# A change to a kernel

A Trainium2 kernel in Tile. Each change is traced through the code before it is run; then its result is given, and at the end why.

## The inputs

From the reference program:

~~~python
D_MODEL = 1024
BATCH = 1
SEQ = 2048
DEPTH = 1
GLA_HEADS = 4
GLA_DK = 64
GLA_DV = 128
GLA_QK_WIDTH = GLA_HEADS * GLA_DK
GLA_WIDTH = GLA_HEADS * GLA_DV
GATE_RANK = 16
GATE_NORMALIZER = 16.0
CHUNK = 64
CONV_WIDTH = D_MODEL // 2
CONV_GROUPS = 8
CONV_K = 3
MIX_WIDTH = GLA_WIDTH + CONV_WIDTH
D_FF = int(math.ceil(8 * D_MODEL / 3 / 256) * 256)
NORM_EPS = 1e-6
COL_Q = GLA_QK_WIDTH
COL_K = GLA_QK_WIDTH
COL_V = GLA_WIDTH
COL_G = GLA_WIDTH
COL_A = GATE_RANK
COL_CB = CONV_WIDTH
COL_CC = CONV_WIDTH
COL_CH = CONV_WIDTH
IN_COLS = COL_Q + COL_K + COL_V + COL_G + COL_A + COL_CB + COL_CC + COL_CH
kernel_name = "hymba_gla_shortconv_block"
_drawn_inputs = setup_inputs
def setup_inputs(seed: int = 0) -> dict:
    key = jax.random.key(seed)
    ks = jax.random.split(key, 16)
    f32 = jnp.float32
    n = lambda k, shape, scale: (jax.random.normal(k, shape, f32) * scale)
    return {
        "x": n(ks[0], (BATCH, SEQ, D_MODEL), 1.0),
        "norm1_g": 1.0 + n(ks[1], (DEPTH, D_MODEL), 0.02),
        "w_in": n(ks[2], (DEPTH, D_MODEL, IN_COLS), D_MODEL ** -0.5),
        "w_gate_up": n(ks[3], (DEPTH, GATE_RANK, GLA_QK_WIDTH), GATE_RANK ** -0.5),
        "b_gate": n(ks[4], (DEPTH, GLA_QK_WIDTH), 0.01),
        "gla_norm_g": 1.0 + n(ks[5], (DEPTH, GLA_DV), 0.02),
        "conv_w": n(ks[6], (DEPTH, CONV_K, CONV_WIDTH), CONV_K ** -0.5),
        "w_out": n(ks[7], (DEPTH, MIX_WIDTH, D_MODEL), MIX_WIDTH ** -0.5),
        "norm2_g": 1.0 + n(ks[8], (DEPTH, D_MODEL), 0.02),
        "w_ffn_gate": n(ks[9], (DEPTH, D_MODEL, D_FF), D_MODEL ** -0.5),
        "w_ffn_up": n(ks[10], (DEPTH, D_MODEL, D_FF), D_MODEL ** -0.5),
        "w_ffn_down": n(ks[11], (DEPTH, D_FF, D_MODEL), D_FF ** -0.5),
        "norm_f_g": 1.0 + n(ks[12], (D_MODEL,), 0.02),
    }
def setup_inputs(seed=0):
    import zlib
    import numpy as np
    out = dict(_drawn_inputs(seed))
    spreads = {}
    factors = {'b_gate': 8.0, 'gla_norm_g': 6.834, 'norm2_g': 4.98, 'norm_f_g': 2.887}
    for name, (base, spread) in spreads.items():
        noise = np.random.default_rng([zlib.crc32(name.encode()), seed]).standard_normal(out[name].shape)
        drawn = base * np.exp(spread * noise) if base else spread * noise
        out[name] = __import__('jax').numpy.asarray(drawn.astype(out[name].dtype))
    for name, factor in factors.items():
        out[name] = (out[name] * factor).astype(out[name].dtype)
    return out
~~~

## The kernel

This version passes the check below. Parts that the changes do not touch are left out, as marked.

~~~python
from contextlib import ExitStack
from collections import deque
from itertools import chain
import concourse.bass as bass
import concourse.tile as tile
from concourse import mybir
from concourse._compat import with_exitstack
from concourse.masks import make_identity
F32 = mybir.dt.float32
F32R = mybir.dt.float32r
U32 = mybir.dt.uint32
I32 = mybir.dt.int32
AF = mybir.ActivationFunctionType
ALU = mybir.AluOpType
PSUM = bass.MemoryType.PSUM
DRAM = bass.MemoryType.DRAM
P = 128
D = 1024
SEQ = 2048
PB = 512
NB = SEQ // PB
KD = D // P
PT = PB // P
HEADS = 4
DFF = 2816
NF = DFF // P
GROUPS = (0, 2, 5, 8)
LAST_GROUP = GROUPS[-1]
EARLY = 7
EPS = 1e-6
PRODUCTS = [
    ("A11", "B11"), ("S1", "T1"), ("S2", "T2"), ("A12", "B21"),
    ("S3", "T3"), ("S4", "B22"), ("A22", "T4"),
]
LATER = ("B21", "T3", "B22", "T4")
WHOLE = ("T3", "B22", "T4")
C_G1, C_G2, C_GF, C_BG, C_GN, C_CW = 0, 8, 16, 24, 26, 27
N_SMALL = 39
@with_exitstack
def tile_hymba_block(ctx, tc, x, xt, win, wa, wgu, wout, wffn, wdown, wdown_first, small, out):
    nc = tc.nc
    act, dve, pool, pe = nc.scalar, nc.vector, nc.gpsimd, nc.tensor
    def pool_of(name, bufs, **kw):
        return ctx.enter_context(tc.tile_pool(name=name, bufs=bufs, **kw))
    const = pool_of("const", 1)
    opp = pool_of("opp", 28)
    rawp = pool_of("rawp", 2)
    wqp = pool_of("wqp", 4)
# ... lines 49 to 51 left out
    dram = pool_of("dram", 1, space=DRAM)
    mixing = ExitStack()
    mixer = mixing.enter_context(tc.tile_pool(name="mixer", bufs=1))
    mtiny = mixing.enter_context(tc.tile_pool(name="mtiny", bufs=2))
    bx = [mixing.enter_context(tc.tile_pool(name="bx", bufs=11)), None]
    ident = const.tile([P, P], F32, name="ident")
    make_identity(nc, ident)
    ones = const.tile([P, P], F32, name="ones")
    dve.memset(ones[:], 1.0)
    mask = mixer.tile([P, 2, P], F32, name="mask")
    dve.memset(mask[:], 1.0)
    pool.affine_select(
        out=mask[:], in_=mask[:], compare_op=ALU.is_ge, fill=0.0, base=0,
        pattern=[[0, 2], [1, P]], channel_multiplier=-1,
    )
    one_t = ones[:, 0:1]
    eps = const.tile([P, 1], F32, name="eps")
    dve.memset(eps[:], EPS)
    sml = const.tile([P, N_SMALL], F32, name="sml")
    nc.sync.dma_start(sml[:], small)
    wgu_sb = mixer.tile([64, 256], F32, name="wgu_sb")
    wa_sb = mixer.tile([P, 23 * 32], F32R, name="wa_sb")
    dve.memset(wa_sb[:].bitcast(F32), 0.0)
    scores = mixer.tile([P, HEADS, P], F32, name="scores")
    dve.memset(scores[:], 0.0)
    carry = mixer.tile([P, HEADS, P], F32, name="carry")
    dve.memset(carry[:], 0.0)
    state = [mixer.tile([P, P], F32, name=f"state{i}") for i in range(2)]
    halo = mixer.tile([P, 4, 2], F32, name="halo")
    dve.memset(halo[:], 0.0)
    def scratch(name, n):
        return [
            [dram.tile([P, PB], F32, name=f"{name}{b}_{i}") for i in range(n)] for b in range(NB)
        ]
    def made_ahead(name, n):
        return dram.tile([P, PB] if n in WHOLE else [P, 2, PB], F32, name=name)
    s_kq, s_d, s_v, s_g = scratch("sk", 4), scratch("sd", 2), scratch("sv", 4), scratch("sg", 4)
    s_x1 = scratch("sx", KD)
    s_mix = [[dram.tile([P, 2, PB], F32, name=f"sm{b}_{k}") for k in range(4)] for b in range(NB)]
    s_gla = [dram.tile([P, HEADS, 2, PB], F32, name=f"sgla{b}") for b in range(NB)]
# ... lines 92 to 98 left out
        ]
        for half in range(2)
    ]
    s_h2 = {n: [dram.tile([P, PB], F32, name=f"sf{n}_{k}") for k in range(4)] for n in LATER}
    s_h2p = {
        n: [made_ahead(f"sh{n}_{k}", n) for k in range(4)] for _, n in PRODUCTS
    }
    s_h1 = {
        n: [made_ahead(f"si{n}_{k}", n) for k in range(4)] for _, n in PRODUCTS
    }
    def col(c):
        return sml[:, c : c + 1]
    def bank(name="mm"):
        return ps.tile([P, PB], F32, name=name, tag="mm")
    def tt(name):
        return tp.tile([P, PB], F32, name=name, tag="t")
    def bt(name, shape=(P, PB)):
        return bx[0].tile(list(shape), F32, name=name, tag="b")
    def load(dst, src):
        return nc.sync.dma_start(dst, src)
    def store(dst, src):
        return nc.sync.dma_start(dst, src)
    last_hi, last_lo, raw_loads = [], [], []
    second_weights = []
    def split(src, hi, lo):
        last_hi[:] = [act.activation(hi, src, AF.Copy)]
        last_lo[:] = [dve.tensor_tensor(lo, src, hi.bitcast(F32), ALU.subtract)]
        return last_lo[0]
    def rsqrt(y, v, l, y0):
        act.activation(l, v, AF.Ln)
        act.activation(y0, l, AF.Exp, scale=-0.5)
        newton(y, v, l, y0)
    def newton(y, v, l, y0):
        dve.tensor_tensor(l, y0, y0, ALU.mult)
        dve.scalar_tensor_tensor(l, l, -0.5, v, ALU.mult, ALU.mult)
        dve.scalar_tensor_tensor(y, l, 1.5, y0, ALU.add, ALU.mult)
    def column_rstd(ssq, n, rb=None):
        rb = ssq if rb is None else rb
        tot = bank("tot")
        pe.matmul(tot[:], ones[:], ssq[:], start=True, stop=True)
        finish_rstd(rb, tot, n)
        return rb
    def psum_rstd(ssq, n):
        tot, rb = bank("tot"), bank("rb_ps")
        pe.matmul(tot[:], ones[:], ssq[:], start=True, stop=True)
        finish_rstd(ssq, tot, n, rb)
        return rb
    def position_rstd(n, *sums, into=()):
        s, rb = bank("rs"), bank("rb_ps")
        tot, v, l = [s[:, i * PT : (i + 1) * PT] for i in range(3)]
        y = tiny.tile([P, PT], F32, name="py", tag="py")[:]
        for t in range(PT):
            for i, ssq in enumerate(sums):
                pe.matmul(
                    tot[:, t : t + 1], ssq[:, t * P : (t + 1) * P], one_t, start=i == 0,
                    stop=i == len(sums) - 1,
                )
        dve.tensor_scalar(v, tot, 1.0 / n, EPS, ALU.mult, ALU.add)
        li = l.bitcast(I32)
        dve.tensor_scalar(li, v.bitcast(I32), 1, None, ALU.arith_shift_right)
        dve.tensor_scalar(y.bitcast(I32), li, -1, 0x5F3759DF, ALU.mult, ALU.add)
        for _ in range(3):
            dve.tensor_tensor(l, v, y, ALU.mult)
            dve.scalar_tensor_tensor(l, l, -0.5, y, ALU.mult, ALU.mult)
            dve.scalar_tensor_tensor(y, l, 1.5, y, ALU.add, ALU.mult)
        rep = bt("rep", (P, PT, P))
        last_rep[:] = [
# ... lines 166 to 172 left out
    def finish_rstd(v, tot, n, rb=None):
        l, y0 = bt("l"), bt("y0")
        act.activation(l[:], tot[:], AF.Ln, bias=eps[:], scale=1.0 / n)
        act.activation(y0[:], l[:], AF.Exp, scale=-0.5)
        dve.tensor_scalar(v[:], tot[:], 1.0 / n, EPS, ALU.mult, ALU.add)
        newton((v if rb is None else rb)[:], v[:], l[:], y0[:])
    background = []
    pace, ahead, hurry = [0], [], []
    def step():
        while background:
            try:
                next(background[0])
                return
            except StopIteration:
                background.pop(0)
    def tick():
        pace[0] += 1
        if pace[0] % 2 == 0 or hurry:
            step()
        elif ahead and pace[0] % 4 == 1:
            next(ahead[0], None)
    def unhurried():
        hurry.clear()
        yield
    def pause(n):
        for _ in range(n):
            yield
    def drain_background(until=lambda: False):
        while background and not until():
            step()
    def split_op(src):
        o = opp.tile([P, 2, PB], F32R, name="op", tag="op")
        split(src, o[:, 0, :], o[:, 1, :])
        return o
    def no_operands():
        return {b: [] for _, b in PRODUCTS}
    def combine(src, g, rb, put):
        order = [kj for k in range(4) for kj in ((k, 0), (k, 1), (k + 4, 1), (k + 4, 0))]
        ahead = deque()
        def fetch():
            if order:
                k, j = order.pop(0)
                h = bt("h")
                load(h[:], src(k, j))
                ahead.append((k, j, h))
        def quad():
            k, j, h = ahead.popleft()
            fetch()
            return scaled(col(g + k), rb[j], h)
        fetch()
        fetch()
        for k in range(4):
# ... lines 225 to 227 left out
            b12, t1 = quad(), bt("t1")
            pool.tensor_tensor(t1[:], b12[:], b11[:], ALU.subtract)
            put("T1", k, t1)
            yield
            b22 = quad()
            pool.tensor_tensor(t1[:], b22[:], t1[:], ALU.subtract)
            put("T2", k, t1)
            yield
            pool.tensor_tensor(b12[:], b22[:], b12[:], ALU.subtract)
            put("T3", k, b12)
            yield
            b21 = quad()
            put("B21", k, b21)
            yield
            pool.tensor_tensor(t1[:], b21[:], t1[:], ALU.subtract)
            put("T4", k, t1)
            yield
            put("B22", k, b22)
            yield
    def build_first(quad, w):
        ops = {b: [] for _, b in PRODUCTS}
        h, o = {}, {}
        quarters = ("A11", "A12"), ("A21", "A22")
        los = []
        for j in range(2):
            for r in range(2):
                o[r, j] = bank()
            for k in range(KD):
                with ExitStack() as stack:
                    if len(los) > 1:
                        stack.enter_context(tc.issue_after(los[-2].ins))
                    h[k, j] = quad(k, j)
                x = opp.tile([P, 2, PB], F32R, name="op", tag="op")
                los.append(split(h[k, j][:], x[:, 0, :], x[:, 1, :]))
                if j == 0 and k >= PT:
                    row_squares(1, k - PT)
                name = ("B11", "B12")[j] if k < 4 else ("B21", "B22")[j]
                ops.setdefault(name, []).append(x)
                c = slice(k % 4 * P, (k % 4 + 1) * P)
                for r in range(2):
                    q = w[quarters[r][k // 4]]
                    pe.matmul(o[r, j][:], q[:, 0, c], x[:, 0, :], start=k == 0, stop=False)
                    pe.matmul(o[r, j][:], q[:, 0, c], x[:, 1, :], start=False, stop=False)
                    pe.matmul(o[r, j][:], q[:, 1, c], x[:, 0, :], start=False, stop=k == KD - 1)
            if j == 0:
                rbs[1] = rows_rstd(squares[1])
        def differences(wanted):
            for n, y, a, b in (
                ("T1", (0, 0), (0, 1), (0, 0)), ("T2", (0, 0), (4, 1), (0, 0)),
                ("T3", (0, 1), (4, 1), (0, 1)), ("T4", (0, 0), (4, 0), (0, 0)),
            ):
                for k in range(4 if n in wanted else 0):
                    yy, aa, bb = [h[k + dk, j] for dk, j in (y, a, b)]
                    with tc.issue_after(los[-1].ins):
                        pool.tensor_tensor(yy[:], aa[:], bb[:], ALU.subtract)
                    with tc.issue_after(second_weights[0].ins):
                        ops[n].append(split_op(yy[:]))
        return ops, [(r, j, o[r, j], True) for j in range(2) for r in range(2)], differences
    def plain_unit(src, ops, differences):
        raw = raw_weights(src)
        us, columns = [], (("B11", "B21"), ("B12", "B22"))
        w = [weight_quarter(raw[:, i, :]) for i in (0, 1, 3, 2)]
        second_weights[:] = last_lo
        differences(("T1", "T2", "T3"))
        for r in range(2):
            for j in range(2):
                o = bank()
                for i, n in enumerate(columns[j]):
                    for k in range(4):
                        product_step(o, w[2 * r + i], ops[n], k, i == 0)
                    tick()
                us.append((r, j, settled(o, True), False))
        return us
    halves = []
    def weight_quarter(src):
        n = src.shape[-1]
        if halves:
            h = halves.pop()
        else:
            h = wqp.tile([P, 2, PB], F32R, name="wq", tag="wq")
            if n == PB // 2:
                halves.append(h[:, :, n:])
            h = h[:, :, 0:n]
        split(src, h[:, 0, :], h[:, 1, :])
        return h
    def raw_weights(src):
        n = src.shape[-1]
        raw = rawp.tile([P, 4 * PB], F32, name="raw", tag="raw")[:, 0 : 4 * n]
        raw = raw.rearrange("p (a n) -> p a n", a=4)
        raw_loads.append(load(raw, src))
        return raw
    def unit_weights(src, raw=None):
        raw = raw_weights(src) if raw is None else raw
        n = src.shape[-1]
        a11, a12, a22, a21 = [raw[:, i, :] for i in range(4)]
        s1 = rawp.tile([P, PB], F32, name="s1", tag="s1", bufs=1)[:, 0:n]
        w = {"A11": weight_quarter(a11)}
        pool.tensor_tensor(s1, a21, a22, ALU.add)
        pool.tensor_tensor(a21, a11, a21, ALU.subtract)
        pool.tensor_tensor(a11, s1, a11, ALU.subtract)
        w["S1"] = weight_quarter(s1)
        w["S2"] = weight_quarter(a11)
        w["A12"] = weight_quarter(a12)
        w["S3"] = weight_quarter(a21)
        pool.tensor_tensor(a12, a12, a11, ALU.subtract)
        w["S4"] = weight_quarter(a12)
        w["A22"] = weight_quarter(a22)
        halves.clear()
        return w
    def product_step(o, w, op, k, first):
        n = len(op)
        c = slice(k * P, (k + 1) * P)
        wh, wl = w[:, 0, c], w[:, 1, c]
        xh, xl = op[k][:, 0, :], op[k][:, 1, :]
        pe.matmul(o[:], wh, xh, start=first and k == 0, stop=False, skip_group_check=True)
        pe.matmul(o[:], wh, xl, start=False, stop=False, skip_group_check=True)
        return pe.matmul(o[:], wl, xh, start=False, stop=k == n - 1, skip_group_check=True)
    def unit(src, ops, into=None, onto=None, raw=None):
        w = unit_weights(src, raw)
        def mul(i, o=None):
            first = o is None
            o = bank() if first else o
            n, m = PRODUCTS[i]
            for k in range(len(ops[m])):
                product_step(o, w[n], ops[m], k, first)
            tick()
            return o
        def plus(t, o):
            dve.tensor_tensor(t[:], o[:], t[:], ALU.add)
            return t
        def copied(name, o, at):
            if onto is not None:
                return plus(onto[at], o)
            t = tt(name) if into is None else into[at]
            act.activation(t[:], o[:], AF.Copy)
            return t
        oa = mul(0)
        c11 = copied("c11", oa, (0, 0))
        ob = mul(1)
        c22 = copied("c22", ob, (1, 1))
        mul(2, oa)
        c12 = copied("c12", oa, (0, 1))
        plus(c11, mul(3))
        mul(4, oa)
        plus(c22, oa)
        mul(5, ob)
        plus(c12, ob)
        mul(6, oa)
        if into is not None or onto is not None:
            copied("c21", oa, (1, 0))
        return [(0, 0, c11, False), (1, 1, c22, False), (0, 1, c12, False), (1, 0, oa, True)]
    def settled(c, in_psum):
        if not in_psum:
            return c
        s = tt("c11")
        act.activation(s[:], c[:], AF.Copy)
        return s
    last_silu = []
    def silu(c, in_psum):
        s = tt("sg") if in_psum else c
        last_silu[:] = [act.activation(s[:], c[:], AF.Silu)]
        return s
    def row_stats(b):
        ssq = mtiny.tile([P, PT, 2], F32, name="ssq", tag="ssq")
        def fetch(t):
            xs = [bt("xn") for _ in range(2)]
            for e, xn in enumerate(xs):
                r0 = b * PB + t * P
                with tc.issue_after(second_weights[0].ins):
                    load(xn[:], x[r0 : r0 + P, e * PB : (e + 1) * PB])
            return xs
        nxt = fetch(0)
        yield
        for t in range(PT):
            xs = nxt
            if t + 1 < PT:
                nxt = fetch(t + 1)
            for e, xn in enumerate(xs):
                act.activation(xn[:], xn[:], AF.Square, accum_out=ssq[:, t, e : e + 1])
            yield
        dve.tensor_tensor(ssq[:, :, 0], ssq[:, :, 0], ssq[:, :, 1], ALU.add)
        rbs[b] = rows_rstd(ssq)
    def rows_rstd(ssq):
        v, l, y0 = [mtiny.tile([P, PT], F32, name=n, tag=n) for n in ("msq", "rl", "ry")]
        dve.tensor_scalar(v[:], ssq[:, :, 0], 1.0 / D, EPS, ALU.mult, ALU.add)
        rsqrt(v[:], v[:], l[:], y0[:])
        rb_ps = bank("rb_ps")
        for t in range(PT):
            rep = mtiny.tile([P, P], F32, name="rep", tag="rep")
            dve.tensor_copy(rep[:], v[:, t : t + 1].to_broadcast([P, P]))
            pe.transpose(rb_ps[:, t * P : (t + 1) * P], rep[:], ident[:])
        return rb_ps
    rbs, raws, first_weights, last_load, rows, squares = {}, {}, {}, [], {}, {}
    def row_squares(b, t):
        act.activation(rows[b, t], rows[b, t], AF.Square, accum_out=squares[b][:, t, 0:1])
    def first_loads():
        raw = rawp.tile([P, 4, PB], F32, name="raw", tag="raw")
        for b in range(2):
            squares[b] = mtiny.tile([P, PT, 2], F32, name="ssq", tag="ssq")
            for t in range(PT):
                xr = opp.tile([P, 2 * PB], F32, name="xr", tag="op")
                rows[b, t] = xr[:]
                r0 = b * PB + t * P
                load(xr[:], x[r0 : r0 + P, :])
            for k in range(KD):
                if b == 0 and k % 4 == 0:
                    for i in ((0, 3), (1, 2))[k // 4]:
                        raw_loads.append(load(raw[:, i, :], win[0][:, i, :]))
                h = bt("h") if b else tt("h")
                raws[b, k] = h
                last_load[:] = [load(h[:], xt[b, :, k, :])]
        for t in range(PT):
            row_squares(0, t)
        rbs[0] = rows_rstd(squares[0])
        for n, i in (("A11", 0), ("A21", 3), ("A12", 1), ("A22", 2)):
            first_weights[n] = weight_quarter(raw[:, i, :])
    def scaled(g, rb, h):
        dve.scalar_tensor_tensor(h[:], h[:], g, rb[:], ALU.mult, ALU.mult)
        return h
    def gate_weights():
        raw = bt("wa", (P, KD, 32))
        load(raw[:], wa)
        top = wa_sb[:, 0 : 12 * 32].rearrange("p (k e c) -> p k e c", e=6, c=16)
        low = wa_sb[:, 12 * 32 : 20 * 32].rearrange("p (k e c) -> p k e c", e=4, c=16)
        r0, r1 = raw[:, 0:4, 0:16], raw[:, 4:8, 0:16]
        with tc.issue_after(second_weights[0].ins):
            split(r0, top[:, :, 2, :], top[:, :, 3, :])
            split(r0, top[:, :, 4, :], top[:, :, 5, :])
            split(r1, low[:, :, 2, :], low[:, :, 3, :])
        yield
    def build_h():
        def quad(k, j):
            return scaled(col(C_G1 + k), rbs[j], raws[j, k])
        return build_first(quad, first_weights)
    def h1_ahead():
        def put(n, k, h):
            if n in WHOLE:
                store(s_h1[n][k][:], h[:])
                return
            hi, lo = [bx[0].tile([P, PB], F32R, name=e, tag="b") for e in ("hi", "lo")]
            split(h[:], hi[:], lo[:])
            for e, y in enumerate((hi, lo)):
                store(s_h1[n][k][:, e, :], y[:].bitcast(F32))
        yield from combine(lambda k, j: xt[2 + j, :, k, :], C_G1, (rbs[2], rbs[3]), put)
    def load_pairs(src):
        ops = no_operands()
        for _, n in PRODUCTS:
            ops[n] = [(load_whole if n in WHOLE else load_pair)(p) for p in src[n]]
        return ops
    def load_whole(src):
        o = opp.tile([P, 2, PB], F32R, name="op", tag="op")
        load(o[:, 1, :].bitcast(F32), src[:])
        split(o[:, 1, :].bitcast(F32), o[:, 0, :], o[:, 1, :])
        return o
    def load_pair(src):
        o = opp.tile([P, 2, PB], F32R, name="op", tag="op")
        load(o[:].bitcast(F32), src[:])
        return o
    def gate(half, ops):
        a = bank("a_ps")
        names = "B11", "T1", "B21", "B22"
        for n in names:
            for k in range(4):
                q = {"B11": 3 * k + 1, "T1": 3 * k, "B21": 2 * k + 13, "B22": 2 * k + 12}[n]
                w = wa_sb[:, 32 * q : 32 * q + P]
                for e in range(2):
                    pe.matmul(
                        a[:], w, ops[n][k][:, e, :], start=(n, k, e) == ("B11", 0, 0),
                        stop=n == "B22" and k == 3 and e == 1, skip_group_check=True,
                    )
        a_sb = bt("a_sb")
        act.activation(a_sb[:], a[:], AF.Copy)
        yield
        for j in range(2):
            small = decays[2 * half + j] = [
                mtiny.tile([P, 2, PT], F32, name=n, tag=n, bufs=4) for n in ("em", "dn", "el")
            ]
            for i in range(2):
                z, r = bank("z"), slice(32 * j, 32 * j + 32)
                pe.matmul(
                    z[:], wgu_sb[r, i * P : (i + 1) * P], a_sb[r, :], start=True, stop=True
                )
                forget_gate(2 * half + j, i, z, *small)
                yield
    def forget_gate(b, i, z, em, dn, el):
        bg = col(C_BG + i)
        t1, t2 = bt("g1"), bt("g2")
        act.activation(t1[:], z[:], AF.Abs, bias=bg)
        dve.tensor_scalar(t2[:], z[:], bg, 0.0, ALU.add, ALU.min)
        act.activation(t1[:], t1[:], AF.Exp, scale=-1.0)
        act.activation(t1[:], t1[:], AF.Ln, bias=one_t)
        dve.tensor_tensor(t2[:], t2[:], t1[:], ALU.subtract)
        for t in range(PT):
            s = slice(t * P, (t + 1) * P)
            dve.tensor_tensor_scan(t1[:, s], ones[:], t2[:, s], 0.0, ALU.mult, ALU.add)
        bs = t1.rearrange("p (a b) -> p a b", b=P)
        dd = t2.rearrange("p (a b) -> p a b", b=P)
        act.activation(em[:, i, :], bs[:, :, 63], AF.Exp, scale=1.0 / 16.0)
        dve.tensor_tensor(dd, bs, bs[:, :, 63:64].to_broadcast([P, PT, P]), ALU.subtract)
        act.activation(el[:, i, :], dd[:, :, P - 1], AF.Exp, scale=1.0 / 16.0)
        dve.tensor_tensor(dn[:, i, :], em[:, i, :], el[:, i, :], ALU.mult)
        store(s_d[b][i][:], t2[:])
    def in_proj(half, ops, first=None, differences=None):
        def units():
            for u in range(12):
                with ExitStack() as stack:
                    if half == 0 and u == 1:
                        stack.enter_context(tc.issue_after(last_load[0].ins))
                    if half or u > 1:
                        us = unit(win[u], ops)
                    else:
                        us = plain_unit(win[u], ops, differences) if u else first
                if half == 0 and u == 1:
                    del ops["B12"]
# ... lines 542 to 551 left out
        for i0 in (0, 2):
            cc = {(r, j): settled(c, p) for r, j, c, p in next(units)}
            ch = {(r, j): c for r, j, c, _ in next(units)}
            for r in range(2):
                i = i0 + r
                left = halo[:, i, :]
                for j in range(2):
                    s = tp.tile([P, PB + 2], F32, name="u", tag="t")
# ... lines 560 to 564 left out
                    for n in (1, 2):
                        dve.scalar_tensor_tensor(
                            y[:], s[:, n : n + PB], col(C_CW + 4 * n + i), y[:], ALU.mult, ALU.add
                        )
                if half == 0:
                    act.activation(halo[:, i, :], left, AF.Copy)
            for r, j, c, _ in next(units):
                y = cc[r, j]
                dve.tensor_tensor(y[:], c[:], y[:], ALU.mult)
                hi = tp.tile([P, PB], F32R, name="hi", tag="t")
# ... lines 575 to 578 left out
    def gla_half(half):
        chunks = [(b, t) for b in (2 * half, 2 * half + 1) for t in range(PT)]
        with tc.issue_after(last_silu[0].ins):
            tables = act.preload_act_table_set("natural_log_exp_and_others")
        with tc.issue_after(tables.ins):
            nxt = gla_load(*chunks[0])
        o = None
        for n, (b, t) in enumerate(chunks):
            cur = nxt
            s = gla_scores(b, t, *cur)
            yield
            if o is not None:
                gla_finish(*chunks[n - 1], *o)
                yield
# ... lines 593 to 596 left out
        gla_finish(b, t, *o)
        done.add((b, t))
        yield
    decays = {}
    done = set()
    def gla_load(b, t):
        s = slice(t * P, (t + 1) * P)
        kq, e, vt, g = [bt(n, (P, 4, P)) for n in ("kq", "ee", "vt", "gt")]
        for dst, src in ((kq, s_kq[b]), (e[:, 2:4, :], s_d[b]), (vt, s_v[b]), (g, s_g[b])):
            for i, r in enumerate(src):
                load(dst[:, i, :], r[:, s])
        act.activation(e[:, 0:2, :], e[:, 2:4, :], AF.Exp, scale=-1.0 / 16.0)
        act.activation(e[:, 2:4, :], e[:, 2:4, :], AF.Exp, scale=1.0 / 16.0)
# ... lines 610 to 614 left out
    def gla_scores(b, t, kq, kt, v, g):
        sc = [ps.tile([P, 2, P], F32, name="sc", tag="mm") for _ in range(2)]
# ... lines 617 to 623 left out
        kt_ps = ps.tile([P, 2, P], F32, name="kt_ps", tag="mm")
        for i in range(2):
            pe.transpose(kt_ps[:, i, :], kq[:, i, :], ident[:])
        v_ps = ps.tile([P, HEADS, P], F32, name="v_ps", tag="mm")
# ... lines 628 to 637 left out
    def gla_outputs(b, t, kq, kt, v, g):
        first = b == 0 and t == 0
        _, dn, el = decays[b]
        o = ps.tile([P, HEADS, P], F32, name="o_ps", tag="mm")
        for h in range(HEADS):
            pe.matmul(o[:, h, :], scores[:, h, :], v[:, h, :], start=True, stop=first)
            if not first:
                pe.matmul(o[:, h, :], kq[:, 2 + h // 2, :], carry[:, h, :], start=False, stop=True)
        if b < NB - 1 or t < PT - 1:
            kv = ps.tile([P, 2, P], F32, name="kv", tag="mm")
# ... lines 648 to 653 left out
            for i in range(2):
                last = el[:, i, t : t + 1]
                if first:
                    dve.tensor_scalar(state[i][:], kv[:, i, :], last, None, ALU.mult)
                else:
                    kvs = mtiny.tile([P, P], F32, name="kvs", tag="kvs", bufs=1)
                    dve.tensor_scalar(kvs[:], kv[:, i, :], last, None, ALU.mult)
                    dve.scalar_tensor_tensor(
                        state[i][:], state[i][:], dn[:, i, t : t + 1], kvs[:], ALU.mult, ALU.add
                    )
        ssq, l, y0 = [mtiny.tile([P, HEADS], F32, name=n, tag=n) for n in ("hsq", "hl", "hy")]
        sq = mtiny.tile([P, P], F32, name="sq", tag="rep")
        for h in range(HEADS):
            act.activation(sq[:], o[:, h, :], AF.Square, accum_out=ssq[:, h : h + 1])
        dve.tensor_scalar(ssq[:], ssq[:], 1.0 / P, EPS, ALU.mult, ALU.add)
        rsqrt(ssq[:], ssq[:], l[:], y0[:])
        osb = bt("osb", (P, HEADS, P))
# ... lines 671 to 673 left out
    def gla_finish(b, t, osb, g):
        ot = ps.tile([P, HEADS, P], F32, name="ot", tag="mm")
        for h in range(HEADS):
            pe.transpose(ot[:, h, :], osb[:, h, :], ident[:])
        dve.scalar_tensor_tensor(osb[:], ot[:], col(C_GN), g[:], ALU.mult, ALU.mult)
        split(osb[:], g[:].bitcast(F32R), osb[:].bitcast(F32R))
        for e, y in enumerate((g, osb)):
            store(s_gla[b][:, :, e, t * P : (t + 1) * P], y[:])
    def plain_weights(src, n):
        raw = rawp.tile([P, 4, PB], F32, name="raw", tag="raw")
        load(raw[:, 0:n, :], src)
        for i in range(n):
            h = weight_quarter(raw[:, i, :])
            for k in range(4):
                yield h[:, 0, k * P : (k + 1) * P], h[:, 1, k * P : (k + 1) * P]
    def sum_squares(ssq, y, first):
        if first:
            act.activation(ssq[:], y, AF.Square)
        else:
            q = tt("q")
            act.activation(q[:], y, AF.Square)
            pool.tensor_tensor(ssq[:], ssq[:], q[:], ALU.add)
    def build_mix(half):
        def pair(b, k):
            return load_pair(s_gla[b][:, k] if k < HEADS else s_mix[b][k - HEADS])
        return [[pair(2 * half + j, k) for j in range(2)] for k in range(KD)]
    def out_proj(half, ops, ahead=None, rest=None):
        ssq = []
        ws = chain.from_iterable(plain_weights(wout[u], 4) for u in range(4))
        for d0 in range(0, KD, 2):
            o = {(e, j): bank() for e in range(2) for j in range(2)}
            for k in range(KD):
# ... lines 706 to 715 left out
                if k == 3:
                    ys = {}
                    for e in range(2):
                        for j in range(2):
                            ys[e, j] = tt("y")
                            load(ys[e, j][:], xt[2 * half + j, :, d0 + e, :])
                if half:
                    for _ in range(1 if d0 == KD - 2 else 2):
                        next(rest if d0 == KD - 2 else ahead, None)
                tick()
            if d0 == 0:
                ssq += [
                    tiny.tile([P, PB], F32, name=f"ssx{j}", tag=f"ssx{j}", bufs=1)
                    for j in range(2)
                ]
            for e in range(2):
                for j in range(2):
                    b, dt = 2 * half + j, d0 + e
                    y = ys[e, j]
                    dve.tensor_tensor(y[:], y[:], o[e, j][:], ALU.add)
                    store(s_x1[b][dt][:], y[:])
                    sum_squares(ssq[j], y[:], dt == 0)
        return ssq
    def h2_first(ssq, ops):
# ... lines 740 to 742 left out
        for j in range(2):
            rb.append(tiny.tile([P, PB], F32, name="rb2", tag="rb"))
            column_rstd(ssq[j], D, rb[j])
            yield
        def put(n, k, h):
            if n in LATER:
                store(s_h2[n][k][:], h[:])
            else:
                ops[n].append(split_op(h[:]))
        yield from combine(lambda k, j: s_x1[j][k][:], C_G2, rb, put)
    def h2_rest(ops):
        hs = deque()
        order = [(n, k) for n in LATER for k in range(4)]
        def fetch():
            if order:
                n, k = order.pop(0)
                h = bt("h")
                load(h[:], s_h2[n][k][:])
                hs.append((n, h))
        for _ in range(4):
# ... lines 763 to 769 left out
    def h2_ahead(ssq):
        rb = []
        for j in range(2):
            for _ in range(2):
                yield
            rb.append(psum_rstd(ssq[j], D))
        def put(n, k, h):
            if n in WHOLE:
                store(s_h2p[n][k][:], h[:])
            else:
                store_split(s_h2p[n][k], h)
        yield from combine(lambda k, j: s_x1[2 + j][k][:], C_G2, rb, put)
    def load_h2():
        ops, loads = no_operands(), raw_loads[-2]
        for _, n in PRODUCTS:
            for k in range(4):
                with tc.issue_after(loads.ins):
                    o = (load_whole if n in WHOLE else load_pair)(s_h2p[n][k])
                ops[n].append(o)
        return ops
    def ffn_up(half, ops):
        for m in range(NF // 2):
# ... lines 792 to 798 left out
            for y, p, q in ((t1, b12, b11), (t2, b22, t1), (t3, b22, b12), (t4, b21, t2)):
                pool.tensor_tensor(y[:], p[:], q[:], ALU.subtract)
            values = [("B11", b11), ("B21", b21), ("B22", b22)]
            if half == 1 and m >= LAST_GROUP:
# ... lines 803 to 805 left out
    def split_later(dst, values):
        for n, y in values:
            if n in WHOLE:
                store(dst[n][:], y[:])
        for n, y in values:
            if n not in WHOLE:
                store_split(dst[n], y)
                yield
    def store_split(dst, y):
        o = bx[1].tile([P, 2, PB], F32R, name="so", tag="so")
        split(y[:], o[:, 0, :], o[:, 1, :])
        store(dst[:], o[:].bitcast(F32))
    def act_op(half, m, n):
        return (load_whole if n in WHOLE else load_pair)(s_act[half][m][n])
    def ffn_down(half):
        y, early = {}, {}
        def group_op(m, n):
            return early.pop((m, n)) if (m, n) in early else act_op(half, m, n)
        for u, m0 in enumerate(GROUPS):
# ... lines 825 to 829 left out
            if u:
                raw = raw_weights(wdown[4 * u - 4])
                with tc.issue_after(raw_loads[-1].ins):
                    ops = {n: [group_op(m, n) for m in ms] for _, n in PRODUCTS}
            else:
                ops = {n: [group_op(m, n) for m in ms] for _, n in PRODUCTS}
            if last and half:
                begun = set()
                ssq = [
                    tiny.tile([P, PB], F32, name=f"ssx{j}", tag=f"ssx{j}", bufs=1) for j in range(2)
                ]
            for d0 in range(0, KD, 2):
# ... lines 842 to 846 left out
                if u == 0:
                    for d in (d0, d0 + 1):
                        if d < KD - 1:
                            pair = opp.tile([P, 2, PB], F32, name="y", tag="op")
# ... lines 851 to 853 left out
                    continue
                xs = []
                if u < 3:
                    for d in (d0, d0 + 1):
                        xs.append((y[d, u - 1], bt("x1")))
                        load(xs[-1][1][:], s_x1[2 * half + u - 1][d][:])
                if last and half and d0 == KD - 2:
                    last_unit(src, ops, [act_op(half, m, "B12") for m in ms], y, ssq)
# ... lines 862 to 864 left out
                for r, j in ((0, 0), (1, 1), (0, 1), (1, 0)):
                    yy = onto[r, j]
                    if last and half:
                        sum_squares(ssq[j], yy, j not in begun)
                        begun.add(j)
                    elif last:
                        store(s_x1[2 * half + j][d0 + r][:], yy)
                for yy, x1 in xs:
                    pool.tensor_tensor(yy, x1[:], yy, ALU.add)
        if half == 0:
            ahead[:] = [finish_later(half)]
    def finish_later(half):
        for j in range(2):
            ssq = tiny.tile([P, PB], F32, name="ssx0", tag="ssx0", bufs=1)
            for d in range(KD):
                y = bt("y")
                load(y[:], s_x1[2 * half + j][d][:])
                yield
                sum_squares(ssq, y[:], d == 0)
            yield
            rb = position_rstd(D, ssq)
            for d in range(KD):
                y = bt("y")
                load(y[:], s_x1[2 * half + j][d][:])
                yield
                dve.scalar_tensor_tensor(y[:], y[:], col(C_GF + d), rb[:], ALU.mult, ALU.mult)
                store(out[2 * half + j, :, d, :], y[:])
    def last_unit(src, ops, b12, y, ssq):
        raw = raw_weights(src)
        w = [weight_quarter(raw[:, i, :]) for i in (0, 1, 3, 2)]
        columns = (ops["B11"], ops["B21"]), (b12, ops["B22"])
        def gain(d, j):
            act.activation(y[d, j], y[d, j], AF.Copy, scale=col(C_GF + d))
        def norm(j, q):
            copied = bank("rb_ps")
            rb = position_rstd(D, ssq[j], q, into=[copied])
            act.activation(ssq[j][:], copied[:], AF.Copy)
            return rb
        def scale(j, d, rb):
            eng, by = (dve, rb) if rb is not None else (pool, ssq[j])
            eng.tensor_tensor(y[d, j], y[d, j], by[:], ALU.mult)
            store(out[2 + j, :, d, :], y[d, j])
# ... lines 907 to 910 left out
        for j in range(2):
            for r in range(2):
                o = bank()
                with ExitStack() as stack:
                    if j or r:
                        stack.enter_context(tc.issue_after(done.ins))
                    for i in range(2):
                        for k in range(len(b12)):
                            done = product_step(o, w[2 * r + i], columns[j][i], k, i == 0)
                yy = y[KD - 2 + r, j]
                added = dve.tensor_tensor(yy, o[:], yy, ALU.add)
                q[j] = tt("q")
                act.activation(q[j][:], yy, AF.Square)
                gain(KD - 2 + r, j)
                if not r:
                    pool.tensor_tensor(ssq[j][:], ssq[j][:], q[j][:], ALU.add)
                if j and not r:
                    rb = norm(0, q[0])
                    for d in (2, 5, 6):
                        scale(0, d, None)
        for d in (0, 1):
            with tc.issue_after(added.ins):
                scale(0, d, rb)
        rb1 = norm(1, q[1])
        for d in (3, 4, 7):
            with tc.issue_after(last_rep[0].ins):
                scale(0, d, rb)
        for d in range(KD):
            scale(1, d, None if d in (2, 5) else rb1)
    act.preload_act_table_set("natural_log_exp_and_others")
    first_loads()
    for i in range(4):
        load(wgu_sb[16 * i : 16 * i + 16, :], wgu[0:16, :])
    ops, first, differences = build_h()
    hurry.append(True)
    background.extend(
        [
            gate_weights(), pause(9), row_stats(2), row_stats(3), gate(0, ops), unhurried(),
            h1_ahead(),
        ]
    )
    in_proj(0, ops, first, differences)
    drain_background(lambda: len(background) < 2)
    ops = load_pairs(s_h1)
    background.append(gate(1, ops))
    in_proj(1, ops)
    drain_background(lambda: (1, PT - 1) in done)
    ssq = out_proj(0, build_mix(0))
    drain_background(lambda: (3, PT - 1) in done)
    h2 = no_operands()
    ssq = out_proj(1, build_mix(1), h2_first(ssq, h2), h2_rest(h2))
    ahead.append(h2_ahead(ssq))
    mixing.close()
    bx[:] = [
        ctx.enter_context(tc.tile_pool(name=n, bufs=bufs, reuse_waits="tile"))
        for n, bufs in (("fx", 11), ("fo", 3))
    ]
    for half in range(2):
        ffn_up(half, load_h2() if half else h2)
        ffn_down(half)
    drain_background()
    for _ in ahead[0]:
        pass
_INS = ["x", "xt", "win", "wa", "wgu", "wout", "wffn", "wdown", "wdown_first", "small"]
_OUTS = [((NB, P, KD, PB), "float32")]
def _layout(i):
    import numpy as np
    c = np.ascontiguousarray
    x = np.asarray(i["x"])[0]
# ... lines 980 to 982 left out
    def tiles(m, c0):
        return m[:, c0 : c0 + P].reshape(-1, P, P)
    def unit(m, c0, c1):
        t0, t1 = tiles(m, c0), tiles(m, c1)
        quads = [t0[:4], t0[4:], t1[4:], t1[:4]]
        return np.stack(quads).transpose(2, 0, 1, 3).reshape(P, 4, PB)
    win = [unit(w, s, s + P) for s in (k, q, v, v + 256, g, g + 256)]
    for i0 in (0, 256):
# ... lines 991 to 999 left out
    def stream(m, n, group):
        t = np.stack([tiles(m, d * P) for d in range(KD)])
        t = t.reshape(KD // group, group, -1, P, P).transpose(0, 2, 1, 3, 4).reshape(n, 16, P, P)
        return t.transpose(0, 2, 1, 3).reshape(n, P, 4, PB)
    wd = np.asarray(i["w_ffn_down"])[0]
    def down(m0, n):
        us = []
        for d0 in range(0, KD, 2):
            t0, t1 = [tiles(wd, (d0 + e) * P)[2 * m0 : 2 * (m0 + n)] for e in range(2)]
            us.append(np.stack([t0[0::2], t0[1::2], t1[1::2], t1[0::2]]))
        return np.stack(us).transpose(0, 3, 1, 2, 4).reshape(-1, P, 4, n * P)
    small = np.concatenate(
        [
# ... lines 1013 to 1020 left out
    return {
        "x": c(x),
        "xt": c(x.reshape(NB, PB, KD, P).transpose(0, 3, 2, 1)),
        "win": c(np.stack(win)),
        "wa": wa,
        "wgu": wgu.reshape(P, 256),
        "wout": c(stream(np.asarray(i["w_out"])[0], 4, 2)),
        "wffn": c(np.stack(ff)),
        "wdown": c(np.concatenate([down(m0, 3) for m0 in (2, 5, 8)])),
        "wdown_first": c(down(0, 2)),
        "small": c(small),
    }
def kernel(**inputs):
    import numpy as _np
    import concourse.bacc as _bacc
    import concourse.tile as _tile
    from concourse import mybir as _mybir
    from concourse.bass_utils import run_bass_kernel_spmd as _run
    nc = _bacc.Bacc("TRN2", target_bir_lowering=False, num_devices=1)
    given = _layout(inputs)
    arrays, args = {}, []
    for name in _INS:
        a = given[name]
        arrays[f"in_{name}_dram"] = a
        args.append(
            nc.dram_tensor(
# ... lines 1047 to 1049 left out
    for i, (shape, dtype) in enumerate(_OUTS):
        dt = _mybir.dt.from_np(_np.dtype(dtype))
        args.append(nc.dram_tensor(f"out_{i}_dram", shape, dt, kind="ExternalOutput").ap())
    with _tile.TileContext(nc, schedule_with_timeline_sim=True) as tc:
        tile_hymba_block(tc, *args)
    r = _run(nc, [arrays], core_ids=[0])
# ... lines 1056 to 1058 left out
~~~

## The check

Each version is built for the chip and then run in the instruction-level simulator with its race detector on. The run must end, and the outputs must be finite and agree with the reference within bounds. A version can fail by a data race, a semaphore race, a deadlock, NaN or inf, wrong values, a read of memory that it has not written, or a refusal by the build. The simulator fills memory that was never written with NaN and refuses most reads of bytes that still belong to an earlier tile. Tile gives a tile its slot at its first write; tiles of one tag take their slots in the order in which the code first writes them, while other ready work may be reordered; a deadlock over slots is found when the kernel is built. The race detector takes semaphore waits and drains, with what follows from them, as order. Queue order serves between TensorE's matmuls and transposes, except in the row-tile case below; on another engine it does not order a compute instruction's write after an earlier compute instruction's read, whatever the distance. It also counts as data races, when nothing orders them, two engines on one PSUM bank and 32-partition quadrant, reads included; two matmuls from different row tiles of one tiling mode into one bank and quadrant; and two Pool instructions in which different Q7 cores both read or both write the same 16 partitions, the cores being counted from each operand's start partition. A wait on an engine's compute instruction covers its earlier compute instructions. Most reads of SBUF or PSUM bytes last written under another tensor's name are refused, padding included.

## Change 1, to the kernel above

~~~diff
--- before.py
+++ after.py
@@ -1,4 +1,4 @@
-from contextlib import ExitStack
+from contextlib import ExitStack, contextmanager
 from collections import deque
 from itertools import chain
 import concourse.bass as bass
@@ -12,6 +12,7 @@
 I32 = mybir.dt.int32
 AF = mybir.ActivationFunctionType
 ALU = mybir.AluOpType
+SYNC = mybir.DependencyInfo(mybir.DependencyClass.Sync, mybir.DependencyReason.DATA)
 PSUM = bass.MemoryType.PSUM
 DRAM = bass.MemoryType.DRAM
 P = 128
@@ -119,7 +120,13 @@
     def store(dst, src):
         return nc.sync.dma_start(dst, src)
     last_hi, last_lo, raw_loads = [], [], []
-    second_weights = []
+    second_weights, unit_splits = [], []
+    @contextmanager
+    def behind(marks):
+        with ExitStack() as stack:
+            for m in marks:
+                stack.enter_context(tc.issue_after(m.ins))
+            yield
     def split(src, hi, lo):
         last_hi[:] = [act.activation(hi, src, AF.Copy)]
         last_lo[:] = [dve.tensor_tensor(lo, src, hi.bitcast(F32), ALU.subtract)]
@@ -278,16 +285,18 @@
             ):
                 for k in range(4 if n in wanted else 0):
                     yy, aa, bb = [h[k + dk, j] for dk, j in (y, a, b)]
-                    with tc.issue_after(los[-1].ins):
-                        pool.tensor_tensor(yy[:], aa[:], bb[:], ALU.subtract)
-                    with tc.issue_after(second_weights[0].ins):
+                    made = pool.tensor_tensor(yy[:], aa[:], bb[:], ALU.subtract)
+                    tc.add_manual_dep(
+                        made.ins, los[-1].ins.name, SYNC, reason="not beside the first splits"
+                    )
+                    with behind(second_weights):
                         ops[n].append(split_op(yy[:]))
         return ops, [(r, j, o[r, j], True) for j in range(2) for r in range(2)], differences
     def plain_unit(src, ops, differences):
         raw = raw_weights(src)
         us, columns = [], (("B11", "B21"), ("B12", "B22"))
         w = [weight_quarter(raw[:, i, :]) for i in (0, 1, 3, 2)]
-        second_weights[:] = last_lo
+        second_weights[:] = last_hi + last_lo
         differences(("T1", "T2", "T3"))
         for r in range(2):
             for j in range(2):
@@ -344,6 +353,7 @@
         return pe.matmul(o[:], wl, xh, start=False, stop=k == n - 1, skip_group_check=True)
     def unit(src, ops, into=None, onto=None, raw=None):
         w = unit_weights(src, raw)
+        unit_splits[:] = last_hi + last_lo
         def mul(i, o=None):
             first = o is None
             o = bank() if first else o
@@ -393,8 +403,7 @@
             xs = [bt("xn") for _ in range(2)]
             for e, xn in enumerate(xs):
                 r0 = b * PB + t * P
-                with tc.issue_after(second_weights[0].ins):
-                    load(xn[:], x[r0 : r0 + P, e * PB : (e + 1) * PB])
+                load(xn[:], x[r0 : r0 + P, e * PB : (e + 1) * PB])
             return xs
         nxt = fetch(0)
         yield
@@ -402,11 +411,13 @@
             xs = nxt
             if t + 1 < PT:
                 nxt = fetch(t + 1)
-            for e, xn in enumerate(xs):
-                act.activation(xn[:], xn[:], AF.Square, accum_out=ssq[:, t, e : e + 1])
-            yield
-        dve.tensor_tensor(ssq[:, :, 0], ssq[:, :, 0], ssq[:, :, 1], ALU.add)
-        rbs[b] = rows_rstd(ssq)
+            with behind(second_weights):
+                for e, xn in enumerate(xs):
+                    act.activation(xn[:], xn[:], AF.Square, accum_out=ssq[:, t, e : e + 1])
+            yield
+        with behind(unit_splits):
+            dve.tensor_tensor(ssq[:, :, 0], ssq[:, :, 0], ssq[:, :, 1], ALU.add)
+            rbs[b] = rows_rstd(ssq)
     def rows_rstd(ssq):
         v, l, y0 = [mtiny.tile([P, PT], F32, name=n, tag=n) for n in ("msq", "rl", "ry")]
         dve.tensor_scalar(v[:], ssq[:, :, 0], 1.0 / D, EPS, ALU.mult, ALU.add)
@@ -450,7 +461,7 @@
         top = wa_sb[:, 0 : 12 * 32].rearrange("p (k e c) -> p k e c", e=6, c=16)
         low = wa_sb[:, 12 * 32 : 20 * 32].rearrange("p (k e c) -> p k e c", e=4, c=16)
         r0, r1 = raw[:, 0:4, 0:16], raw[:, 4:8, 0:16]
-        with tc.issue_after(second_weights[0].ins):
+        with behind(second_weights):
             split(r0, top[:, :, 2, :], top[:, :, 3, :])
             split(r0, top[:, :, 4, :], top[:, :, 5, :])
             split(r1, low[:, :, 2, :], low[:, :, 3, :])
~~~

### Trace

1. Hunks in the diff's order.
 - Imports: `contextmanager` is added.
 - `SYNC`: a `DependencyInfo` with class Sync.
 - `unit_splits` and `behind(marks)`: one `issue_after` per mark; with no marks, no edge.
 - `differences`: the Pool subtraction loses `issue_after(los[-1].ins)` and gains a manual Sync dependency; `split_op` goes behind both marks. Tags "b", "h", "op".
 - `plain_unit`: `second_weights` becomes the last ACT split and the last DVE split.
 - `unit`: `unit_splits` becomes the hi and lo of the unit's last weight quarter. Tag "wq", 4 slots.
 - `row_stats`: loads lose their edge; the squares go behind `second_weights`; the final add and `rows_rstd` go behind `unit_splits`. Tags "ssq", "msq", "rep", "mm".
 - `gate_weights`: splits behind both marks.

2. Names and legality. `last_hi + last_lo` is a new list of two instructions, so later splits do not alter it. `behind` yields once inside its stack, and no generator `yield` lies inside a `with behind(...)` block, so the edges do not leak into other code. No new operand or tile appears.

3. `differences`. Previously `issue_after(los[-1].ins)` named a DVE instruction around a Pool one; such a block adds edges only on the mark's own engine, so it did nothing. Now `made` gets a synchronised edge to the last first-block split. Does that order lose anything? For T1, k=0, Pool writes `h[0,0]` from `h[0,1]` and `h[0,0]`; the earlier split reads are still tracked by Tile. With `made` waiting on a split traced before it, and that split needing nothing that waits for the Pool subtraction, the edge makes no cycle. Closed.

4. Removed edges on loads. `load` runs on the sync queue, while the old mark was a DVE instruction, so the block was empty in effect. `xn` slots of tag "b" are still ordered by Tile. Closed.

5. Squares and gate splits behind `second_weights`. Is the list ever empty there? The first `tick()` is in `plain_unit`, after `second_weights[:] = last_hi + last_lo`. The four quarters of that unit reuse the four "wq" slots of `first_weights`, which the first products release without needing any background work. The squares therefore wait for something that finishes by itself. Closed.

6. When does the end of `row_stats(2)` run? `hurry` is set, so every `tick()` makes one `step()`. Background order: `gate_weights()`, `pause(9)`, `row_stats(2)`.
 - Step 1: `gate_weights` yields.
 - Steps 2 to 10: it ends and the nine pauses yield.
 - Step 11: `row_stats(2)` fetches and yields.
 - Steps 12 to 15: t = 0, 1, 2, 3.
 - Step 16: the add and `rows_rstd`, then `row_stats(3)` starts.

7. Which tick is the sixteenth? u=0 uses `first`, with no tick. u=1 is `plain_unit`: four outputs with two ticks each, ticks 1 to 8. u=2 is `unit` with seven `mul` calls, ticks 9 to 15. u=3 begins at tick 16, which ends its `mul(0)`. Lines 542 to 551 of `in_proj` are left out; the printed ticks give this count.

8. What is `unit_splits` at tick 16? `w = unit_weights(src, raw)` for u=3 has been traced, then `unit_splits[:] = last_hi + last_lo`. The last quarter there is `w["A22"]`. Thus the final `ssq` add and the DVE and ACT work of `rows_rstd` wait for the A22 split of u=3.

9. Can A22 of u=3 be split? `win[u]` has quarters of width 512, so `halves` is not used and each quarter takes a whole "wq" slot out of 4. The order is A11, S1, S2, A12, S3, S4, A22. A22 is the seventh, so three of the first six must have been released, each by its product:
 - product 0 (A11), into `oa`;
 - product 1 (S1), into `ob`, a new bank;
 - product 2 (S2), into `oa` again;
 - product 3 (A12), into a new bank;
 - products 4 and 5 (S3, S4) add into `oa` and `ob` through the code that follows.
 Without a new bank, which releases remain? Product 0, and product 2 after c11 is copied; also product 4, `mul(4, oa)`. This last one needs a closer look.

10. Product 4 reads S3, the fifth quarter, which takes A11's slot. It adds into `oa` after `c12 = copied("c12", oa, (0, 1))`, and needs no new bank. But `oa` accumulates in code order on TensorE: product 4 is traced after products 1 and 3. If the scheduler may lift it past them, it could release a third slot. S4 takes S2's slot as sixth, then A22 could take S3's slot. So the bank count alone does not settle it; TensorE order decides.

11. What does the order of "mm" demand? In `rows_rstd`, `rb_ps = bank("rb_ps")` is first written by `pe.transpose(rb_ps[...], rep[:], ident[:])`, traced at tick 16, between `mul(0)` and `ob = mul(1)`. Tiles of one tag are first written in code order, so `ob` cannot get its bank before `rb_ps`. `rep` comes from `dve.tensor_copy`, inside the `behind(unit_splits)` block, hence after A22's lo split on DVE.

12. Does lifting product 4 help? Operand `T3` of product 4 is built already, in `differences`. Yet its predecessor for `S3` apart, the ordinary route is that products 1 and 3 wait on `rb_ps`, `rb_ps` waits on the A22 split, and A22 waits for a slot. The slot order of "wq" itself permits S3 after A11 and S4 after S2. Only an early product 4, ahead of the blocked products 1 and 3, would open the ring; `copied("c12")` and the "t" tag order also bear on it, since c22, copied from `ob`, is first written into tag "t" before c12. c12 is allocated by `tt("c12")` after `tt("c22")`, and c22's first write reads `ob`. So c12 cannot be written before product 1, and product 4, which adds into `oa` after c12 is read, is blocked too. (`into` is None here.) The ring is closed.

13. Remaining place: `row_stats(3)` ends at step 21, the sixth tick of u=3, where both new banks are already traced; its marks need nothing behind it.

14. Weighing. The ring is A22 split, "wq" slot, product 1, bank `ob`, bank `rb_ps`, `rep`, A22 split. It exists on every schedule, and slot cycles are found at build. The forecast is a deadlock; the reservation is the unprinted lines of `in_proj`, which could shift the tick count.

Verdict before the run: it deadlocks (chance of passing: 17 in 100).

### Result

The version deadlocked.

~~~text
DeadlockException: Deadlock detected!
Tile raw_1581 (needed by I-1582, InstDMACopy from kernel.py::119) is waiting for a slot of tag 'raw' (without tag= or offset=, a tile's tag is its name) of pool 'rawp' (bufs=2); all of that tag's slots are held by raw_1121, raw_1378.
Tile wq_1146 (needed by I-1147, InstActivation from kernel.py::131) is waiting for a slot of tag 'wq' (without tag= or offset=, a tile's tag is its name) of pool 'wqp' (bufs=4); all of that tag's slots are held by wq_1130, wq_1136, wq_1139, wq_1143.
If the tiles on a line above must be live at the same time, raise bufs= for their tag or give some of them another tag.
  line 1064, in kernel: with _tile.TileContext(nc, schedule_with_timeline_sim=True) as tc:
~~~

## Trying a fix

Steps 11 and 12 found this ring. Counting the names from raw_1121 makes wq_1146 the A22 quarter; S1, A12, S3 and S4 (wq_1130, 1136, 1139, 1143) hold the four slots. raw_1581 only queues behind. The mark must be a split needing no later product: A12, the fourth.

~~~diff
--- before.py
+++ after.py
@@ -338,4 +338,5 @@
         w["S2"] = weight_quarter(a11)
         w["A12"] = weight_quarter(a12)
+        unit_splits[:] = last_hi + last_lo
         w["S3"] = weight_quarter(a21)
         pool.tensor_tensor(a12, a12, a11, ALU.subtract)
@@ -354,5 +355,4 @@
     def unit(src, ops, into=None, onto=None, raw=None):
         w = unit_weights(src, raw)
-        unit_splits[:] = last_hi + last_lo
         def mul(i, o=None):
             first = o is None
~~~

The A12 split is the fourth in a ring of four, so its slots come from products of the preceding unit, all traced before `rb_ps`. The statistics then need no later product, and `ob` can follow. No tile or byte is added. The remaining risks are the unprinted lines of `in_proj` and a second fault hidden behind the deadlock, such as one brought by the ACT edges on the squares; both look small. Chance of passing: 83 in 100.

The patched version passed the check.

The build now ends and every check passes, as forecast; the patched version was not run on a chip. The patch cures the fault: `rb_ps` waits for no split that needs a later product's slot. It gives up part of the change, since the statistics may now go ahead of the unit's S3, S4 and A22 splits. The try's "must be" is too strict, and A12 is not the only candidate: S3 takes the slot that product 0 frees, and product 0 is traced before `rb_ps`. The message also shows S4 with its slot, freed by product 2, which needs no new bank. No run tries the S3 or S4 split as the mark.

## Why change 1 failed

The rule comes from the check's text: tiles of one tag are first written in the order in which the code writes them. A bank traced between a unit's products must therefore not wait for a split whose slot is freed only by work that itself waits, directly or through other tiles, for a bank first written after it. Before the change, the final add and `rows_rstd` stood at the same tick, but had no edge to any weight split, so `rb_ps` could be written while A22 still waited.

On a chip. The build stops while the instructions are being ordered, so no program exists and nothing reaches a chip.

The trace in hindsight. The forecast was right. Steps 8, 9, 11 and 12 decided it: the mark is the newest unit's A22 split, `rb_ps` stands before `ob`, and only two of the three needed slots come free. Two details are false, though neither bears on the verdict. Step 1 lists a tag "h", but the `h` tiles carry tag "b" (from `bt`) or "t" (from `tt`). Step 10 ends by saying that TensorE order decides, but what blocks product 4 is the "t" order of c22 before c12, as step 12 finds. The holders settle step 10's doubt: S3 is still held, so product 4 did not run early, while S2 is gone, which fits its release by product 2 ahead of product 1. The tick count in step 7 rested on unprinted lines of `in_proj`; the message fits it but does not print the unit's number.

To carry over. When background work is tied behind the newest unit's last weight split, find the tick at which it is traced. Then check whether a PSUM bank it takes comes, in its tag's order, before a product that must free a slot for that split.
